# A change to a kernel

A Trainium2 kernel in raw Bass. Each change is traced through the code before it is run; then its result is given, and at the end why.

## The inputs

From the reference program:

~~~python
D_MODEL = 1024
BATCH = 1
SEQ = 512
DEPTH = 2
NORM_EPS = 1e-6
N_BUCKETS = 32
MAX_DISTANCE = 128
N_ATTN_HEADS = 8
SSM_HEADS = 8
SSM_HEAD_DIM = 64
SSM_D_INNER = SSM_HEADS * SSM_HEAD_DIM
SSM_GROUPS = 2
SSM_STATE = 128
SSM_CONV = 4
SSM_CHUNK = 128
SSM_CONV_CH = SSM_D_INNER + 2 * SSM_GROUPS * SSM_STATE
DSA_HEADS = N_ATTN_HEADS
DSA_HEAD_DIM = 64
IDX_HEADS = 4
IDX_DIM = 64
DSA_TOPK = 256
DSA_Q_BLOCK = 128
EVEN_SPLITS = (SSM_D_INNER, SSM_CONV_CH, SSM_HEADS, DSA_HEADS * DSA_HEAD_DIM, DSA_HEAD_DIM, DSA_HEAD_DIM, IDX_HEADS * IDX_DIM, IDX_DIM, IDX_HEADS)
EVEN_COLS = sum(EVEN_SPLITS)
EVEN_MIX = SSM_D_INNER + DSA_HEADS * DSA_HEAD_DIM
NSA_HEADS = N_ATTN_HEADS
NSA_KV_GROUPS = 2
NSA_HEAD_DIM = 128
NSA_KV_DIM = NSA_KV_GROUPS * NSA_HEAD_DIM
CMP_BLOCK = 32
CMP_STRIDE = 16
SEL_BLOCK = 64
SEL_TOPN = 16
WINDOW = 512
NSA_Q_BLOCK = 32
ODD_SPLITS = (NSA_HEADS * NSA_HEAD_DIM,) + (NSA_KV_DIM,) * 6 + (3 * NSA_HEADS,)
ODD_COLS = sum(ODD_SPLITS)
~~~

The reference program's inputs, by name, type and shape:

~~~text
x: float32 [1, 512, 1024]
rel_bias: float32 [32, 8]
attn_norm: float32 [2, 1024]
ffn_norm: float32 [2, 1024]
even_w_in: float32 [1, 1024, 2508]
even_conv_w: float32 [1, 4, 1024]
even_conv_b: float32 [1, 1024]
even_dt_bias: float32 [1, 8]
even_a_log: float32 [1, 8]
even_d_skip: float32 [1, 8]
even_ssm_norm: float32 [1, 512]
even_q_norm: float32 [1, 64]
even_k_norm: float32 [1, 64]
even_w_out: float32 [1, 1024, 1024]
odd_w_in: float32 [1, 1024, 2584]
odd_q_norm: float32 [1, 128]
odd_kc_norm: float32 [1, 128]
odd_ks_norm: float32 [1, 128]
odd_kw_norm: float32 [1, 128]
odd_cmp_pos_k: float32 [1, 32, 128]
odd_cmp_pos_v: float32 [1, 32, 128]
odd_cmp_k_w1: float32 [1, 4096, 128]
odd_cmp_k_w2: float32 [1, 128, 128]
odd_cmp_v_w1: float32 [1, 4096, 128]
odd_cmp_v_w2: float32 [1, 128, 128]
odd_w_out: float32 [1, 1024, 1024]
moe_router_group: float32 [2, 1024, 4]
moe_router_expert: float32 [2, 4, 1024, 8]
moe_w_gate: float32 [2, 32, 1024, 512]
moe_w_up: float32 [2, 32, 1024, 512]
moe_w_down: float32 [2, 32, 512, 1024]
~~~

## The kernel

This version passes the check below. Parts that the changes do not touch are left out, as marked.

~~~python
from contextlib import ExitStack, contextmanager
import numpy as np
import concourse.bass as bass
from concourse import mybir
F32 = mybir.dt.float32
BF16 = mybir.dt.bfloat16
I32 = mybir.dt.int32
ALU = mybir.AluOpType
ACT = mybir.ActivationFunctionType
AX = mybir.AxisListType
P = 128
SEQ, DM = 512, 1024
NT = SEQ // P
KD = DM // P
EPS = 1e-6
NEG = -1e30
CLAMP = 1e20
TAKEN = -3e38
NB, HEADS = 32, 8
BIAS_W = 2 * SEQ
TW = SEQ + P * (NT - 1)
SH, SD, SN, SG = 8, 64, 128, 2
DI = SH * SD
XBC = DI + 2 * SG * SN
CT = XBC // P
TAPS = 4
HD = 64
IH, ID = 4, 64
TOPK = min(256, SEQ // 4)
# ... lines 30 to 37 left out
O_DT, O_K, O_V = IH, IH + SH, IH + SH + HD
TOK = O_V + HD
EVEN_COLS = C_IW + IH
OG, OD = 2, 128
HPG = HEADS // OG
CB, CS = 32, 16
NC = (SEQ - CB) // CS + 1
# ... lines 45 to 49 left out
MG, EPG = 4, 8
# ... lines 51 to 53 left out
CAP = 64
# ... lines 55 to 66 left out
O_HT = O_X + NT * DM
O_ROWS = O_HT + KD * SEQ
# ... lines 69 to 85 left out
class Chain:
# ... lines 87 to 98 left out
    def enter(self, i, per_trip):
        self.term, self.start, self.per = i * per_trip, self.n, per_trip
    def leave(self, trips):
        assert self.n - self.start == self.per, (self.n - self.start, self.per)
        self.n, self.term = self.start + trips * self.per, None
COUNTS_ON = {
# ... lines 105 to 115 stand in the diff
    "m_cnt": ("ix_mm", 12), "m_routed": ("selm", 3),
}
def past(name):
# ... lines 119 to 122 left out
    def sb(self, name, shape, dt=F32):
        return self.ctx.enter_context(self.nc.sbuf_tensor(name, shape, dt))
# ... lines 125 to 131 left out
def split(ap, *dims):
    names = "abcd"[:len(dims)]
    return ap.rearrange(f"p ({' '.join(names)}) -> p {' '.join(names)}", **dict(zip(names, dims)))
def build(nc, ins, out):
    ctx = ExitStack()
    with ctx:
        ctx.enter_context(nc.allow_non_contiguous_dma(reason="small parameters, channels onto partitions"))
        env = Env(nc, ctx)
        sb, S = env.sb, env.s
        dram = lambda name, shape: nc.dram_tensor(name, shape, F32, kind="Internal").ap()
        arena = sb("arena", [P, ARENA])
        bank = [ctx.enter_context(nc.psum_tensor(f"bank{n}", [P, 512], F32)) for n in range(8)]
        def at(off, *dims):
            n = int(np.prod(dims))
            return split(arena[:, off:off + n], *dims) if len(dims) > 1 else arena[:, off:off + n]
        bias_row_d = dram("bias_row_d", [HEADS, BIAS_W])
        y_d = [dram(f"y_d{n}", [2 * NA, 512]) for n in range(2)]
        ident = sb("ident", [P, P])
        identb = sb("identb", [P, P], BF16)
        ones = sb("ones", [P, P])
        tri = sb("tri", [P, P])
# ... lines 153 to 179 left out
        hT = at(O_HT, KD, SEQ)
# ... lines 181 to 206 left out
        def turn_pe(pe, tag, src, ready, then=None):
# ... lines 208 to 222 left out
        def turn_evac(eng, tag, dst, i, half):
# ... lines 224 to 226 left out
            ins_ = nc.vector.tensor_copy(d, b) if half else nc.scalar.activation(d, b, ACT.Copy)
# ... lines 228 to 231 left out
        TILE_PAIRS = ((0, NT - 1), tuple(range(1, NT - 1)))
        TILES = [i for pair in TILE_PAIRS for i in pair]
        score_bank = [bank[0], bank[1], bank[6], bank[7]]
        class Attention:
# ... lines 236 to 266 left out
                eng.wait_ge(self.sem(f"copied_{u['copy']}"), u["copied"])
# ... lines 268 to 277 left out
                    if "src" in u and u["tile"] == i:
# ... lines 279 to 290 left out
            def turn(self, pe, u):
# ... lines 292 to 294 left out
                if "m" in u:
                    pe.wait_ge(self.sem("ex"), u["a"] + 1)
                    for kt, w in self.tiles(u):
                        mm = nc.tensor.transpose(b[0:w, kt * P:(kt + 1) * P],
# ... lines 299 to 304 stand in the diff
            def values(self, pe, u):
                self.copied(pe, u)
                if u["b"] == 0:
# ... lines 308 to 326 left out
            def copy_out(self, eng, u):
# ... lines 328 to 336 left out
                ins_ = nc.scalar.activation(d, s_, ACT.Copy) if u["copy"] == "act" else nc.vector.tensor_copy(d, s_)
                ins_.then_inc(self.sem(f"copied_{u['copy']}"), 1)
# ... lines 339 to 350 left out
            def dve(self, dve, link):
                N = len(self.seq)
                for t in range(N + 5):
                    if t < N and "m" in self.seq[t]:
# ... lines 355 to 359 left out
                        ins_ = nc.vector.tensor_tensor_reduce(
                            out=self.p[:, u["a"] % 4, 0:L], in0=score_bank[u["a"] % 4][:, 0:L], in1=u["bias"],
                            scale=-1.0, scalar=3e38, op0=ALU.add, op1=ALU.min, accum_out=negm)
                        if u.get("clamp"):
                            link(ins_)
                            ins_ = nc.vector.tensor_scalar(negm, negm, CLAMP, None, ALU.min)
# ... lines 366 to 480 left out
        def mix_turn_out(eng, nt, i, half):
# ... lines 482 to 484 left out
            ins_ = nc.vector.tensor_copy(d, b) if half else nc.scalar.activation(d, b, ACT.Copy)
# ... lines 486 to 500 left out
        T = at(e0, HEADS, TW); e0 += HEADS * TW
        xbcT = at(e0, CT, SEQ + TAPS - 1)
        xtok = at(e0, NT, DI)
        btok = at(e0 + NT * DI, NT, SG * SN)
        state = at(e0 + NT * (DI + SG * SN), DI)
        y_t = at(e0 + NT * (DI + SG * SN) + DI, DI)
        e0 += CT * (SEQ + TAPS - 1)
        O_XBCS = e0
        xbcS = at(e0, CT, SEQ); e0 += CT * SEQ
        z = at(e0, NT, DI); e0 += NT * DI
        O_QROWS = e0
        qrows = at(e0, NT, HEADS * HD); e0 += NT * HEADS * HD
        eqT = at(e0, 4, SEQ); e0 += 4 * SEQ
        k2 = at(e0, SEQ); e0 += 2 * SEQ
        kvd = at(e0, NT, TOK); e0 += NT * TOK
        selm = split(arena[:, e0:e0 + NT * SEQ // 2].bitcast(BF16), NT, SEQ); e0 += NT * SEQ // 2
        O_SCORE = e0
        score = at(e0, NT - 1, SEQ); e0 += (NT - 1) * SEQ
        iqT = at(e0, 2, SEQ); ik2 = at(e0 + 2 * SEQ, SEQ); e0 += 4 * SEQ
        O_EW = e0
# ... lines 521 to 533 stand in the diff
        yjunk = at(O_SS + 3584, DI)
        e_wo = [hT, at(2 * EW + KD * 512, KD, 512)]
        relu = at(O_ROWS, 4, SEQ)
        rows_m = at(O_ROWS, 2, NT, DI)
        mixT = at(2 * EW, KD, SEQ)
        table = at(O_QROWS, BIAS_W)
        brow = at(O_QROWS + BIAS_W, BIAS_W)
        relb = sb("relb", [NB + 1, HEADS])
        conv_w = sb("conv_w", [P, TAPS, CT])
        conv_b = sb("conv_b", [P, CT])
        dt_bias = sb("dt_bias", [P, SH]); a_log = sb("a_log", [P, SH]); d_skip = sb("d_skip", [P, SH])
        head_gain = sb("head_gain", [P, 2])
# ... lines 546 to 552 stand in the diff
        EV_CHUNKS = [[(C_IQ, EVEN_COLS - C_IQ)], [(C_XBC, 512)], [(C_XBC + 512, 512)], [(C_Z, DI)], [(C_Q, HEADS * HD)]]
        W_TOK = IH * ID + ID
        J_IQ, J_IK, J_KV, J_XBC, J_Z, J_Q, J_END = 0, 2, 3, 5, 13, 17, 21
        CHUNK_JOBS = [J_XBC, J_XBC + 4, J_Z, J_Q, J_END]
        SC = [(i, h) for i in range(1, NT) for h in range(IH)]
        def load_chunk(sp, c, chunks, src, bufs, tag, done_jobs):
# ... lines 559 to 562 left out
            for c0, n in chunks[c]:
                sp.dma_start(bufs[c % nbuf][:, :, off:off + n],
                             src[:, c0:c0 + n].rearrange("(k p) c -> p k c", p=P)).then_inc(S(f"{tag}_w{c}"), 16)
                off += n
        def even_sp(sp):
# ... lines 568 to 579 left out
            for k in range(TAPS):
                sp.dma_start(conv_w[:, k, :],
                             ins["even_conv_w"][0, k].rearrange("(c p) -> p c", p=P)).then_inc(S("par_in"), 16)
            for t_, name in ((dt_bias, "even_dt_bias"), (a_log, "even_a_log"), (d_skip, "even_d_skip")):
                sp.dma_start(t_[:], bcast_rows(ins[name][0], SH)).then_inc(S("par_in"), 16)
            for n, name in enumerate(("even_q_norm", "even_k_norm")):
                for half in range(2):
                    sp.dma_start(head_gain[half * HD:(half + 1) * HD, n:n + 1],
                                 ins[name][0].rearrange("(p c) -> p c", c=1)).then_inc(S("par_in"), 16)
            sp.wait_ge(S("brow"), 2)
            sp.dma_start(bias_row_d, brow[0:HEADS, :]).then_inc(S("bias_out"), 16)
            sp.wait_ge(S("bias_out"), 16)
            load_bias(sp, "T_in0")
            for c in range(2, 5):
                load_chunk(sp, c, EV_CHUNKS, w_in, ew, "ep", CHUNK_JOBS)
            sp.wait_ge(S("ep_mm"), J_Q)
            sp.dma_start(ssm_gain, bcast_rows(ins["even_ssm_norm"][0], DI)).then_inc(S("ssm_gain_in"), 16)
# ... lines 597 to 603 stand in the diff
            sp.dma_start(T, src).then_inc(S(done), 16)
        def even_pe(pe):
# ... lines 606 to 608 left out
            def job(n, mms):
                if n >= 4:
                    pe.wait_ge(S("ep_ev"), n - 3)
                for mm_args in mms:
                    for k in range(KD):
                        o, l, r = mm_args(k)
                        mm = nc.tensor.matmul(o, l, r, start=(k == 0), stop=(k == KD - 1))
                mm.then_inc(S("ep_mm"), 1)
            def channels(n, w, c0, hTk=hT):
                b = bank[n % 4]
                job(n, [lambda k: (b[:, :], w[:, k, c0:c0 + P], hT[:, k, :])])
            def tokens(n, w, tiles, cols):
                b = bank[n % 4]
                job(n, [lambda k, i=i, s=s: (b[:, s * cols:(s + 1) * cols], hT[:, k, i * P:(i + 1) * P], w[:, k, 0:cols])
                        for s, i in enumerate(tiles)])
# ... lines 624 to 640 left out
            for j in range(2):
                b2 = bank[(J_KV + j) % 4]
                job(J_KV + j, [lambda k, i=2 * j + t_, t_=t_: (b2[:, t_ * TOK:(t_ + 1) * TOK], hT[:, k, i * P:(i + 1) * P],
                                                              ew[0][:, k, W_TOK:W_TOK + TOK]) for t_ in range(2)])
            def index_scores(i):
                if i == 1:
                    pe.wait_ge(S("ep_ev"), J_IK + 1)
                    pe.wait_ge(S("brow"), 2)
                for h in range(IH):
                    u = (i - 1) * IH + h
                    if u >= 4:
                        pe.wait_ge(S("ix_relu"), u - 3)
                    L, r = (i + 1) * P, slice((h % 2) * ID, (h % 2 + 1) * ID)
                    nc.tensor.matmul(bank[4 + u % 4][:, 0:L], iqT[r, h // 2, i * P:(i + 1) * P], ik2[r, 0:L],
                                     start=True, stop=True).then_inc(S("ix_mm"), 1)
            for c in range(2):
                pe.wait_ge(S(f"ep_w{1 + c}"), 16)
                for j in range(4):
# ... lines 659 to 751 stand in the diff
                turn_evac(act, "n0", hT, i, 0)
            for half in range(2):
                act.wait_ge(S("bias_mm"), half + 1)
                nc.scalar.activation(brow[0:HEADS, half * 512:(half + 1) * 512], bank[4 + half][0:HEADS, :],
                                     ACT.Copy).then_inc(S("brow"), 1)
            def ev(n, dst, src, scale=1.0):
                act.wait_ge(S("ep_mm"), n + 1)
                return nc.scalar.activation(dst, src, ACT.Copy)
            for j in range(2):
                ev(J_IQ + j, iqT[:, j, :], bank[J_IQ + j][:, :]).then_inc(S("ep_ev"), 1)
            ev(J_IK, ik2, bank[J_IK % 4][:, :]).then_inc(S("ep_ev"), 1)
            for j in range(2):
                n = J_KV + j
                ev(n, kvd[:, 2 * j:2 * j + 2, :], split(bank[n % 4][:, 0:2 * TOK], 2, TOK)).then_inc(S("ep_ev"), 1)
            turned(act, "n0")
            def score_relus(i):
                for h in range(IH):
# ... lines 769 to 772 left out
                    nc.scalar.activation(relu[:, u % 4, 0:L], bank[4 + u % 4][:, 0:L], ACT.Relu,
                                         scale=float(ID * IH) ** -0.5).then_inc(S("ix_relu"), 1)
            act.wait_ge(S("pads"), 1)
            for c in range(CT):
# ... lines 777 to 779 left out
                ev(n, xbcT[:, c, TAPS - 1:], bank[n % 4][:, :]).then_inc(S("ep_ev"), 1)
                if c == 0:
                    act.wait_ge(S("par_in"), 16 * 12)
                    act.wait_ge(S("bias_out"), 16)
                if c >= 2:
                    act.wait_ge(S("conv"), c - 1)
                act.wait_ge(S("ep_ev"), n + 1)
# ... lines 787 to 798 stand in the diff
                for c in range(2 * i, 2 * i + 2):
                    act.wait_ge(S("conv"), c + 1)
# ... lines 801 to 838 stand in the diff
            steps = 0
            def c(ins_):
                nonlocal steps
                steps += 1
                ins_.then_inc(S("pool_const"), 1)
            g_ = nc.gpsimd
            c(g_.memset(ident[:], 0.0)); c(g_.memset(ones[:], 1.0)); c(g_.memset(onesb[:], 1.0)); c(g_.memset(tri[:], 1.0))
# ... lines 846 to 869 left out
            pool.wait_ge(S("par_in"), 16 * 12)
            g_.tensor_scalar(head_gain[:, 0:1], head_gain[:, 0:1], HD ** -0.5, None, ALU.mult).then_inc(S("hgain"), 1)
            sums = 0
            for c in range(CT):
                pool.wait_ge(S("taps"), TAPS * (c + 1))
                for k in range(1, TAPS):
                    ins_ = g_.tensor_tensor(xbcS[:, c, :], xbcS[:, c, :], tap[c % 2][:, k - 1, :], ALU.add)
                    if k < TAPS - 1:
                        sums += 1
                        ins_.then_inc(S("tap_sum"), 1)
                        pool.wait_ge(S("tap_sum"), sums)
                ins_.then_inc(S("conv"), 1)
            def head_norm(n, sums):
                pool.wait_ge(S("ssq"), n + 1)
                g_.tensor_scalar(sums, sums, 1.0 / HD, EPS, ALU.mult, ALU.add).then_inc(S("ssq_ms"), 1)
# ... lines 885 to 897 stand in the diff
        def even_dve(dve, link):
            v_ = nc.vector
            for i in range(NT):
# ... lines 901 to 906 stand in the diff
                sc = score[:, i - 1, 0:L]
# ... lines 908 to 1016 stand in the diff
            return ap.rearrange("p a b -> p (a b)")
        def even_weigh(a, pool, u):
            return nc.gpsimd.tensor_tensor(a.coef[:, u["m"] % 4, :], a.sums[:, u["m"] % 4, :], minus1[:, 0:2], ALU.pow)
        def even_finish(a, dve, link, u):
            o = rows_m[:, 1, u["i"], u["j"] * 2 * HD:(u["j"] + 1) * 2 * HD]
            return nc.vector.tensor_tensor(split(o, 2, HD), split(bank[4 + u["m"] % 2][:, 0:2 * HD], 2, HD),
# ... lines 1023 to 1030 stand in the diff
                r = slice(q * HD, (q + 1) * HD)
                units.append(dict(L=L, D=HD, paired=True, q=eqT[r, j, i * P:(i + 1) * P], k=k2[r, 0:L], bias=tile_bias(2 * j + q, i),
                                  v=lambda kt: kvd[:, kt, O_V:O_V + HD], copy=("act", "dve")[q]))
                if i:
                    units[q]["mask"] = selm[:, i, 0:L]
            return units
# ... lines 1037 to 1045 stand in the diff
        oqT = at(o0, HEADS, SEQ); o0 += HEADS * SEQ
        O_KROWS = o0
        krows = at(o0, 2, NT, OKV); o0 += 2 * NT * OKV
# ... lines 1049 to 1054 left out
        blk = [at(o0 + q * OG * CB * NC, CB, OG * NC) for q in range(2)]
# ... lines 1056 to 1102 left out
        def odd_pe(pe):
# ... lines 1104 to 1112 left out
            def tokens(n, w, i, cols):
                job(n, [(bank[n % 4][:, 0:cols], lambda k: hT[:, k, i * P:(i + 1) * P], lambda k: w[:, k, 0:cols])])
# ... lines 1115 to 1280 left out
            def scale_queries(half):
                dve.wait_ge(S("oss_rstd"), past("oss_rstd") + 2 + half)
                for i in range(NT):
                    q_ = split(rows[:, i, half * 512:(half + 1) * 512], 4, OD)
                    v_.tensor_tensor(q_, q_, heads_bc(oss[:, i, 4 * half:4 * half + 4], OD), ALU.mult).then_inc(S("oq_n"), 1)
# ... lines 1286 to 1854 left out
~~~

## The check

Each version is built for the chip and then run in the instruction-level simulator with its race detector on. The run must end, and the outputs must be finite and agree with the reference within bounds. A version can fail by a data race, a semaphore race, a deadlock, NaN or inf, wrong values, a read of memory that it has not written, or a refusal by the build. The simulator fills memory that was never written with NaN and refuses most reads of bytes that still belong to an earlier tile. The race detector takes semaphore waits and drains, with what follows from them, as order. Queue order serves between TensorE's matmuls and transposes, except in the row-tile case below; on another engine it does not order a compute instruction's write after an earlier compute instruction's read, whatever the distance. It also counts as data races, when nothing orders them, two engines on one PSUM bank and 32-partition quadrant, reads included; two matmuls from different row tiles of one tiling mode into one bank and quadrant; and two Pool instructions in which different Q7 cores both read or both write the same 16 partitions, the cores being counted from each operand's start partition. A wait on an engine's compute instruction covers its earlier compute instructions. Most reads of SBUF or PSUM bytes last written under another tensor's name are refused, padding included.

## Change 1, to the kernel above

~~~diff
--- before.py
+++ after.py
@@ -105,11 +105,11 @@
     "T_in1": ("T_in0", 16), "opar_in": ("par_in", 192), "op_ev": ("ep_ev", 21), "op_mm": ("ep_mm", 21),
     "op_w0": ("ep_w0", 16), "op_w1": ("ep_w1", 16), "op_w2": ("ep_w2", 16), "op_w3": ("ep_w3", 16),
     "op_w4": ("ep_w4", 16), "op_w5": ("ep_wkv", 32), "oo_add": ("eo_add", 8), "oo_mm": ("eo_mm", 8),
-    "oo_w0": ("eo_w0", 16), "oo_w1": ("eo_w1", 16), "blk": ("seg", 8), "c_hid": ("cb_mm", 4),
-    "c_rows": ("abc_mm", 8), "cw1_in0": ("table_in", 32), "cw1_in1": ("ssm_gain_in", 16), "gl_exp": ("eac", 1),
+    "oo_w0": ("eo_w0", 16), "oo_w1": ("eo_w1", 16), "blk": ("cbm", 4), "c_hid": ("cb_mm", 4),
+    "c_rows": ("abc_mm", 8), "cw1_in0": ("table_in", 32), "cw1_in1": ("ssm_gain_in", 16), "gl_exp": ("eac", 3),
     "hid_c": ("decay", 8), "kcT": ("z_silu", 4), "kc_ms": ("y_ms", 4), "kc_n": ("dA", 1), "kc_raw": ("a_exp", 1),
     "kc_rstd": ("y_rstd", 4), "kc_ss": ("acum", 1), "kc_turned": ("acum_mm", 1), "ok_n": ("mt", 8),
-    "ok_out": ("tok_out", 8), "ok_turned": ("tok_turned", 8), "oq_n": ("qn", 4), "oq_out": ("qk_out", 5),
+    "ok_out": ("tok_out", 6), "ok_turned": ("tok_turned", 6), "oq_n": ("qn", 4), "oq_out": ("qk_out", 5),
     "oq_turned": ("qk_turned", 5), "oss": ("ssq", 5), "oss_ms": ("ssq_ms", 5), "oss_rstd": ("ssq_rstd", 5),
     "qscale": ("hgain", 1),
     "m_rw": ("bias_out", 16), "m_rmm": ("bias_mm", 2), "m_oh": ("conv", 8),
@@ -299,6 +299,8 @@
                                                  self.p[:, u["a"] % 4, kt * P:kt * P + w], ident[:])
                 else:
                     self.finished(pe, u["needs"])
+                    if u["ready"]:
+                        pe.wait_ge(*u["ready"])
                     for k in range(4):
                         mm = nc.tensor.transpose(b[:, k * P:(k + 1) * P], u["src"][:, k * P:(k + 1) * P], ident[:])
                 mm.then_inc(self.sem("tr"), 1)
@@ -521,13 +523,13 @@
         ew = [at(e0, KD, 512), at(e0 + KD * 512, KD, 512)]
         assert e0 + 2 * KD * 512 + SEQ <= RING * EW, e0
         O_SS = O_EW + KD * 512
-        seg = at(O_SS, SG, 4, P)
+        seg = [at(O_SS, SG, 4, P), at(O_SCORE + (NT - 1) * SEQ, SG, 4, P)]
         cbm = at(O_SS + 1024, SG, P)
         xdt = at(O_SS + 1280, DI)
         xw = at(O_SS + 1792, DI)
         y2 = at(O_SS + 2304, DI)
         ssm_gain = at(O_SS + 2816, DI)
-        krn = at(O_SS + 3328, NT, P)
+        krn = at(O_SCORE + (NT - 1) * SEQ + 1024, NT, P)
         junk = at(O_ROWS + NT * DI, NT, DI)
         kjunk = at(O_SS + 3328, NT, HD)
         tap = [at(O_ROWS + NT * DI, TAPS - 1, SEQ), at(O_QROWS, TAPS - 1, SEQ)]
@@ -546,7 +548,7 @@
         m8 = sb("m8", [P, 8])
         dt = sb("dt", [P, NT, SH]); dt_e = sb("dt_e", [P, NT, SH]); dA = sb("dA", [P, NT, SH])
         acum = sb("acum", [P, NT, SH]); eac = sb("eac", [P, NT, SH])
-        alast = sb("alast", [P, SH]); cdecay = sb("cdecay", [P, SH]); to_end = sb("to_end", [P, SH])
+        alast = sb("alast", [P, NT, SH]); cdecay = sb("cdecay", [P, NT, SH]); to_end = sb("to_end", [P, NT, SH])
         ssq = sb("ssq", [P, NT, HEADS + 1])
         ssg = sb("ssg", [P, 2])
         w_in = ins["even_w_in"][0]
@@ -597,7 +599,6 @@
             sp.wait_ge(S("ep_mm"), J_END)
             sp.dma_start(e_wo[0], ins["even_w_out"][0, :, 0:512].rearrange("(k p) c -> p k c", p=P)).then_inc(S("eo_w0"), 16)
             sp.wait_ge(S("ssm_row"), NT)
-            sp.wait_ge(S("qk_turned"), 1)
             sp.dma_start(e_wo[1], ins["even_w_out"][0, :, 512:1024].rearrange("(k p) c -> p k c", p=P)).then_inc(S("eo_w1"), 16)
         def load_bias(sp, done):
             src = bass.AP(bias_row_d.tensor, 0, [[1, P], [BIAS_W, HEADS], [1, TW]])
@@ -659,93 +660,121 @@
                     if c == 0 and j < NT - 1:
                         index_scores(j + 1)
                     channels(J_XBC + 4 * c + j, ew[(1 + c) % 2], j * P)
-            pe.wait_ge(S("ep_w3"), 16)
-            for i in range(NT):
-                tokens(J_Z + i, ew[1], (i,), DI)
-            pe.wait_ge(S("ep_ev"), J_Q)
-            pe.wait_ge(S("dA"), 1)
-            for i in range(NT):
-                mm = nc.tensor.matmul(bank[3][:, i * SH:(i + 1) * SH], tri[:], dA[:, i, :], start=True, stop=True)
-            mm.then_inc(S("acum_mm"), 1)
-            pe.wait_ge(S("silu"), CT)
-            def ssm_first(i):
-                sl = slice(i * P, (i + 1) * P)
-                if i >= 1:
-                    pe.wait_ge(S("seg"), 2 * i)
-                    pe.wait_ge(S("cbm"), i)
+            def decays(i):
+                pe.wait_ge(S("seg"), 2 * i)
                 for g in range(SG):
                     for h in range(4):
                         mm = nc.tensor.matmul(bank[6 + g][:, h * P:(h + 1) * P],
                                               dA[:, i, 4 * g + h:4 * g + h + 1].broadcast_to((P, P)), tri[:],
                                               start=True, stop=True)
                     mm.then_inc(S("abc_mm"), 1)
-                if i == 0:
-                    pe.wait_ge(S("acum"), 1)
+            def products(i):
+                if i >= 1:
+                    pe.wait_ge(S("cbm"), i)
                 for g in range(SG):
-                    mm = nc.tensor.matmul(bank[3][:, g * P:(g + 1) * P], xbcS[:, 4 + g, sl], xbcS[:, 6 + g, sl],
-                                          start=True, stop=True)
+                    mm = nc.tensor.matmul(bank[3][:, g * P:(g + 1) * P], xbcS[:, 4 + g, i * P:(i + 1) * P],
+                                          xbcS[:, 6 + g, i * P:(i + 1) * P], start=True, stop=True)
                 mm.then_inc(S("cb_mm"), 1)
+            def queries(i):
+                b = q_bank(i)
+                if i in (0, 1):
+                    pe.wait_ge(S("tok_out"), (2, 4)[i])
+                else:
+                    pe.wait_ge(*((S("tok_out"), 5) if i == 2 else (S("sq"), 3)))
+                for k in range(KD):
+                    mm = nc.tensor.matmul(b[:, :], hT[:, k, i * P:(i + 1) * P], ew[0][:, k, :],
+                                          start=(k == 0), stop=(k == KD - 1))
+                mm.then_inc(S("ep_mm"), 1)
+            pe.wait_ge(S("dA"), 1)
+            pe.wait_ge(S("ix_relu"), len(SC))
+            for n, t_ in enumerate((tri, ones)):
+                mm = nc.tensor.matmul(bank[4][:, n * NT * SH:(n + 1) * NT * SH], t_[:], dA[:].rearrange("p i h -> p (i h)"),
+                                      start=True, stop=True)
+            mm.then_inc(S("acum_mm"), 1)
+            decays(0)
+            pe.wait_ge(S("ep_w3"), 16)
+            for i in range(NT):
+                tokens(J_Z + i, ew[1], (i,), DI)
+            pe.wait_ge(S("ep_ev"), J_Q)
+            pe.wait_ge(S("silu"), CT)
+            pe.wait_ge(S("acum"), 1)
+            for i in range(NT):
+                for j in range(4):
+                    mm = nc.tensor.transpose(x_bank[i][:, j * P:(j + 1) * P], xbcS[:, j, i * P:(i + 1) * P], ident[:])
+                mm.then_inc(S("tok_turned"), 1)
+            for pair in range(2):
+                if pair:
+                    products(0)
+                    pe.wait_ge(S("tok_out"), 1)
+                for i in range(2):
+                    for g in range(SG):
+                        mm = nc.tensor.transpose(b_bank[pair][:, (2 * i + g) * P:(2 * i + g + 1) * P],
+                                                 xbcS[:, 4 + g, (2 * pair + i) * P:(2 * pair + i + 1) * P], ident[:])
+                mm.then_inc(S("tok_turned"), 1)
+            pe.wait_ge(S("ep_w4"), 16)
+            queries(0)
+            for i in range(NT):
+                if i < NT - 1:
+                    queries(i + 1)
                 if i >= 1:
                     pe.wait_ge(S("state"), i)
+                    pe.wait_ge(S("sq"), 2)
                     for g in range(SG):
-                        mm = nc.tensor.matmul(bank[1][:, g * 256:(g + 1) * 256], xbcS[:, 6 + g, sl],
+                        mm = nc.tensor.matmul(bank[1][:, g * 256:(g + 1) * 256], xbcS[:, 6 + g, i * P:(i + 1) * P],
                                               state[:, g * 256:(g + 1) * 256], start=True, stop=True)
                     mm.then_inc(S("yoff_mm"), 1)
-            def ssm_second(i):
                 if i < NT - 1:
                     pe.wait_ge(S("xw"), i + 1)
+                    pe.wait_ge(S("tok_out"), 6)
                     for g in range(SG):
                         mm = nc.tensor.matmul(bank[2][:, g * 256:(g + 1) * 256], btok[:, i, g * P:(g + 1) * P],
                                               xw[:, g * 256:(g + 1) * 256], start=True, stop=True)
                     mm.then_inc(S("st_mm"), 1)
+                    decays(i + 1)
+                    products(i + 1)
                 for g in range(SG):
                     pe.wait_ge(S("mt"), 2 * i + g + 1)
                     for h in range(4):
                         hh = 4 * g + h
-                        mm = nc.tensor.matmul(bank[0][:, hh * SD:(hh + 1) * SD], seg[:, g, h, :],
+                        mm = nc.tensor.matmul(bank[0][:, hh * SD:(hh + 1) * SD], seg[i % 2][:, g, h, :],
                                               xdt[:, hh * SD:(hh + 1) * SD], start=True, stop=True)
                 mm.then_inc(S("yd_mm"), 1)
-            ssm_first(0)
-            for i in range(NT):
+                if i == NT - 1:
+                    pe.wait_ge(S("kn"), 2)
+                    for t_ in range(NT):
+                        mm = nc.tensor.transpose(bank[6][:, t_ * P:(t_ + 1) * P], krn[:, t_, :], ident[:])
+                    mm.then_inc(S("qk_turned"), 1)
                 if i >= 1:
-                    pe.wait_ge(S("tok_out"), 2 * i)
-                for j in range(4):
-                    mm = nc.tensor.transpose(bank[4][:, j * P:(j + 1) * P], xbcS[:, j, i * P:(i + 1) * P], ident[:])
-                mm.then_inc(S("tok_turned"), 1)
-                for g in range(SG):
-                    mm = nc.tensor.transpose(bank[5][:, g * P:(g + 1) * P], xbcS[:, 4 + g, i * P:(i + 1) * P], ident[:])
-                mm.then_inc(S("tok_turned"), 1)
-            pe.wait_ge(S("ep_w4"), 16)
-            for i in range(NT):
-                if i >= 1:
-                    ssm_first(i)
-                if i == 0:
-                    pe.wait_ge(S("tok_out"), 2 * NT)
-                if i >= 2:
-                    pe.wait_ge(S("sq"), i)
-                for k in range(KD):
-                    mm = nc.tensor.matmul(bank[4 + i % 2][:, :], hT[:, k, i * P:(i + 1) * P], ew[0][:, k, :],
-                                          start=(k == 0), stop=(k == KD - 1))
-                mm.then_inc(S("ep_mm"), 1)
-                ssm_second(i)
-            pe.wait_ge(S("y_gated"), NT)
-            pe.wait_ge(S("kn"), 2)
-            for i in range(NT):
-                mm = nc.tensor.transpose(bank[0][:, i * P:(i + 1) * P], krn[:, i, :], ident[:])
-            mm.then_inc(S("qk_turned"), 1)
-            for i in range(NT):
-                pe.wait_ge(S("qn"), i + 1)
-                if i >= 2:
-                    pe.wait_ge(S("qk_out"), i)
-                for j in range(4):
-                    mm = nc.tensor.transpose(bank[1 + i % 2][:, j * P:(j + 1) * P], qrows[:, i, j * P:(j + 1) * P], ident[:])
-                mm.then_inc(S("qk_turned"), 1)
+                    turn_queries(pe, i - 1)
+            turn_queries(pe, NT - 1)
             pe.wait_ge(S("qk_out"), NT + 1)
             pe.wait_ge(S("T_in0"), 16)
             pe.wait_ge(S("selm"), NT - 1)
-            pe.wait_ge(S("ssm_row"), NT)
             even_att.pe(pe)
             outproj_pe(pe, even_att, "eo", mixT, e_wo, 0)
+        x_bank = [bank[0], bank[1], bank[2], bank[4]]
+        b_bank = [bank[5], bank[0]]
+        def turn_bank(i):
+            return bank[7] if i == NT - 1 else bank[5]
+        def turn_count(i):
+            return i + 1 if i < 2 else i + 2
+        def q_bank(i):
+            return (bank[1], bank[4], bank[5], bank[4])[i]
+        def turn_queries(pe, i):
+            pe.wait_ge(S("qn"), i + 1)
+            if i == 0:
+                pe.wait_ge(S("sq"), 4)
+            elif i < NT - 1:
+                pe.wait_ge(S("qk_out"), i)
+            for j in range(4):
+                mm = nc.tensor.transpose(turn_bank(i)[:, j * P:(j + 1) * P], qrows[:, i, j * P:(j + 1) * P], ident[:])
+            mm.then_inc(S("qk_turned"), 1)
+        def softplus(act):
+            act.wait_ge(S("dt_abs"), 1)
+            nc.scalar.activation(dt_e[:], dt_e[:], ACT.Exp, scale=-1.0).then_inc(S("dt_exp"), 1)
+            nc.scalar.activation(a_log[:], a_log[:], ACT.Exp).then_inc(S("a_exp"), 1)
+            act.wait_ge(S("dt_exp"), 1)
+            nc.scalar.activation(dt_e[:], dt_e[:], ACT.Ln, bias=1.0).then_inc(S("dt_ln"), 1)
         def even_act(act):
             norm_act(act, "n0", lambda e, i: e.wait_ge(S("x_in"), 16 * NT))
             for i in range(NT):
@@ -787,12 +816,8 @@
                 for k in range(TAPS):
                     nc.scalar.activation(tap[c % 2][:, k - 1, :] if k else xbcS[:, c, :], xbcT[:, c, k:k + SEQ], ACT.Copy,
                                          scale=conv_w[:, k, c:c + 1]).then_inc(S("taps"), 1)
-            def softplus():
-                act.wait_ge(S("dt_abs"), 1)
-                nc.scalar.activation(dt_e[:], dt_e[:], ACT.Exp, scale=-1.0).then_inc(S("dt_exp"), 1)
-                nc.scalar.activation(a_log[:], a_log[:], ACT.Exp).then_inc(S("a_exp"), 1)
-                act.wait_ge(S("dt_exp"), 1)
-                nc.scalar.activation(dt_e[:], dt_e[:], ACT.Ln, bias=1.0).then_inc(S("dt_ln"), 1)
+                if c == CT // 2:
+                    softplus(act)
             for i in range(NT):
                 n = J_Z + i
                 ev(n, z[:, i, :], bank[n % 4][:, :]).then_inc(S("ep_ev"), 1)
@@ -801,38 +826,55 @@
                     nc.scalar.activation(xbcS[:, c, :], xbcS[:, c, :], ACT.Silu, bias=conv_b[:, c:c + 1]).then_inc(S("silu"), 1)
                 act.wait_ge(S("ep_ev"), n + 1)
                 nc.scalar.activation(z[:, i, :], z[:, i, :], ACT.Silu).then_inc(S("z_silu"), 1)
-                if i == 1:
-                    softplus()
-            for i in range(NT):
-                act.wait_ge(S("tok_turned"), 2 * i + 1)
-                nc.scalar.activation(xtok[:, i, :], bank[4][:, :], ACT.Copy).then_inc(S("tok_out"), 1)
-                act.wait_ge(S("tok_turned"), 2 * i + 2)
-                nc.scalar.activation(btok[:, i, :], bank[5][:, 0:SG * SN], ACT.Copy).then_inc(S("tok_out"), 1)
+            act.wait_ge(S("acum"), 1)
+            nc.scalar.activation(eac[:], acum[:], ACT.Exp).then_inc(S("eac"), 1)
+            nc.scalar.activation(cdecay[:], alast[:], ACT.Exp).then_inc(S("eac"), 1)
+            nc.scalar.activation(to_end[:], to_end[:], ACT.Exp).then_inc(S("eac"), 1)
+            for i in range(NT):
+                act.wait_ge(S("tok_turned"), i + 1)
+                nc.scalar.activation(xtok[:, i, :], x_bank[i][:, :], ACT.Copy).then_inc(S("tok_out"), 1)
+            for pair in range(2):
+                act.wait_ge(S("tok_turned"), NT + pair + 1)
+                nc.scalar.activation(btok[:, 2 * pair:2 * pair + 2, :], split(b_bank[pair][:, :], 2, SG * SN), ACT.Copy).then_inc(S("tok_out"), 1)
             act.wait_ge(S("ep_ev"), J_Q)
             nc.scalar.activation(kjunk, kvd[:, :, O_K:O_K + HD], ACT.Square).then_inc(S("sq"), 1)
-            act.wait_ge(S("acum"), 1)
-            nc.scalar.activation(eac[:], acum[:], ACT.Exp).then_inc(S("eac"), 1)
-            for i in range(NT):
-                act.wait_ge(S("alast"), i + 1)
-                nc.scalar.activation(to_end[:], to_end[:], ACT.Exp).then_inc(S("ends"), 1)
-                nc.scalar.activation(cdecay[:], alast[:], ACT.Exp).then_inc(S("ends"), 1)
+            def decays(i):
+                if i >= 2:
+                    act.wait_ge(S("yd_mm"), i - 1)
                 for g in range(SG):
+                    act.wait_ge(S("abc_mm"), 2 * i + g + 1)
+                    for h in range(4):
+                        hh = 4 * g + h
+                        ins_ = nc.scalar.activation(seg[i % 2][:, g, h, :], bank[6 + g][:, h * P:(h + 1) * P], ACT.Relu,
+                                                    bias=acum[:, i, hh:hh + 1], scale=-1.0)
+                    ins_.then_inc(S("seg"), 1)
                     act.wait_ge(S("seg"), 2 * i + g + 1)
-                    nc.scalar.activation(seg[:, g], seg[:, g], ACT.Exp).then_inc(S("decay"), 1)
+                    nc.scalar.activation(seg[i % 2][:, g], seg[i % 2][:, g], ACT.Exp, scale=-1.0).then_inc(S("decay"), 1)
+            def queries(i):
                 act.wait_ge(S("ep_mm"), J_Q + i + 1)
-                nc.scalar.activation(qrows[:, i, :], bank[4 + i % 2][:, :], ACT.Copy).then_inc(S("ep_ev"), 1)
-                nc.scalar.activation(junk[:, i, :], bank[4 + i % 2][:, :], ACT.Square).then_inc(S("sq"), 1)
+                nc.scalar.activation(qrows[:, i, :], q_bank(i)[:, :], ACT.Copy).then_inc(S("ep_ev"), 1)
+                nc.scalar.activation(junk[:, i, :], q_bank(i)[:, :], ACT.Square).then_inc(S("sq"), 1)
+            def turned_queries(i):
+                act.wait_ge(S("qk_turned"), turn_count(i))
+                nc.scalar.activation(eqT[:, :, i * P:(i + 1) * P], split(turn_bank(i)[:, :], 4, P), ACT.Copy,
+                                     scale=head_gain[:, 0:1]).then_inc(S("qk_out"), 1)
+            decays(0)
+            queries(0)
+            act.wait_ge(S("hgain"), 1)
+            for i in range(NT):
+                if i < NT - 1:
+                    queries(i + 1)
+                    decays(i + 1)
+                if i >= 2:
+                    turned_queries(i - 2)
                 act.wait_ge(S("y_gated"), i + 1)
                 for g in range(SG):
                     nc.scalar.activation(yjunk[:, g * 256:(g + 1) * 256], y_t[:, g * 256:(g + 1) * 256], ACT.Square,
                                          accum_out=ssg[:, g:g + 1]).then_inc(S("y_sq"), 1)
-            act.wait_ge(S("qk_turned"), 1)
-            act.wait_ge(S("hgain"), 1)
-            nc.scalar.activation(k2, bank[0][:, :], ACT.Copy, scale=head_gain[:, 1:2]).then_inc(S("qk_out"), 1)
-            for i in range(NT):
-                act.wait_ge(S("qk_turned"), i + 2)
-                nc.scalar.activation(eqT[:, :, i * P:(i + 1) * P], split(bank[1 + i % 2][:, :], 4, P), ACT.Copy,
-                                     scale=head_gain[:, 0:1]).then_inc(S("qk_out"), 1)
+            act.wait_ge(S("qk_turned"), 3)
+            nc.scalar.activation(k2, bank[6][:, :], ACT.Copy, scale=head_gain[:, 1:2]).then_inc(S("qk_out"), 1)
+            for i in range(2, NT):
+                turned_queries(i)
             even_att.act(act)
             outproj_act(act, "eo", 0)
         def even_pool(pool):
@@ -885,13 +927,13 @@
                 pool.wait_ge(S("ssq_ms"), n + 1)
                 half = split(nhalf[:, 0:sums.shape[1] * sums.shape[2]], sums.shape[1], sums.shape[2])
                 g_.tensor_tensor(sums, sums, half, ALU.pow).then_inc(S("ssq_rstd"), 1)
-            for i in range(NT):
+            head_norm(0, ssq[:, :, HEADS:])
+            for i in range(NT):
+                head_norm(i + 1, ssq[:, i:i + 1, 0:HEADS])
                 pool.wait_ge(S("y_sq"), 2 * i + 2)
                 g_.tensor_scalar(ssg[:], ssg[:], 1.0 / (DI // SG), EPS, ALU.mult, ALU.add).then_inc(S("y_ms"), 1)
                 pool.wait_ge(S("y_ms"), i + 1)
                 g_.tensor_tensor(ssg[:], ssg[:], nhalf[:, 0:2], ALU.pow).then_inc(S("y_rstd"), 1)
-                head_norm(i, ssq[:, i - 1:i, 0:HEADS] if i else ssq[:, :, HEADS:])
-            head_norm(NT, ssq[:, NT - 1:NT, 0:HEADS])
             even_att.pool(pool)
         def heads_bc(ap, w):
             return ap.unsqueeze(2).broadcast_to((P, ap.shape[1], w))
@@ -901,6 +943,10 @@
                 norm_row(dve, "n0", i)
             norm_turns(dve, "n0")
             dve.wait_ge(S("ep_ev"), J_KV + 2)
+            dve.wait_ge(S("par_in"), 16 * 12)
+            link(v_.tensor_tensor(dt[:], kvd[:, :, O_DT:O_DT + SH], dt_bias[:].unsqueeze(1).broadcast_to((P, NT, SH)), ALU.add))
+            link(v_.tensor_scalar(dt_e[:], dt[:], -1.0, None, ALU.mult))
+            v_.tensor_tensor(dt_e[:], dt_e[:], dt[:], ALU.max).then_inc(S("dt_abs"), 1)
             for u, (i, h) in enumerate(SC):
                 L = (i + 1) * P
                 dve.wait_ge(S("ix_relu"), u + 1)
@@ -908,109 +954,97 @@
                 v_.scalar_tensor_tensor(sc, relu[:, u % 4, 0:L], kvd[:, i, h:h + 1],
                                         score_base[:, SEQ - L:] if h == 0 else sc, ALU.mult, ALU.add).then_inc(S("ix_acc"), 1)
                 dve.wait_ge(S("ix_acc"), u + 1)
-            def take(sc, n):
-                with dve.Fori(0, n // 16) as r:
-                    link.enter(r, 4)
-                    for _ in range(2):
-                        link(v_.max(m8[:], sc))
-                        link(v_.match_replace(sc, m8[:], sc, TAKEN))
-                    link.leave(n // 16)
-            def raw_dt():
-                dve.wait_ge(S("ep_ev"), J_Z)
-                dve.wait_ge(S("par_in"), 16 * 12)
-                link(v_.tensor_tensor(dt[:], kvd[:, :, O_DT:O_DT + SH], dt_bias[:].unsqueeze(1).broadcast_to((P, NT, SH)), ALU.add))
-                link(v_.tensor_scalar(dt_e[:], dt[:], -1.0, None, ALU.mult))
-                v_.tensor_tensor(dt_e[:], dt_e[:], dt[:], ALU.max).then_inc(S("dt_abs"), 1)
-            for i in range(1, NT):
+            def take(i):
                 L = (i + 1) * P
                 sc = score[:, i - 1, 0:L]
-                take(sc, TOPK // 2)
-                if i == NT - 1:
-                    raw_dt()
-                take(sc, TOPK - TOPK // 2)
+                for _ in range(TOPK // 8):
+                    link(v_.max(m8[:], sc))
+                    link(v_.match_replace(sc, m8[:], sc, TAKEN))
                 v_.tensor_scalar(selm[:, i, 0:L], sc, TAKEN / 2, NEG, ALU.is_gt, ALU.mult).then_inc(S("selm"), 1)
+            take(1)
+            dve.wait_ge(S("dt_ln"), 1)
+            link(v_.scalar_tensor_tensor(dt[:], dt[:], 0.0, dt_e[:], ALU.max, ALU.add))
+            dve.wait_ge(S("a_exp"), 1)
+            v_.scalar_tensor_tensor(dA[:], dt[:], -1.0, a_log[:].unsqueeze(1).broadcast_to((P, NT, SH)),
+                                    ALU.mult, ALU.mult).then_inc(S("dA"), 1)
+            take(2)
+            dve.wait_ge(S("acum_mm"), 1)
+            sums = split(bank[4][:, 0:2 * NT * SH], 2, NT, SH)
+            link(v_.tensor_copy(acum[:], sums[:, 0]))
+            link(v_.tensor_copy(alast[:], sums[:, 1]))
+            v_.tensor_tensor(to_end[:], alast[:], acum[:], ALU.subtract).then_inc(S("acum"), 1)
+            take(3)
             def key_sums():
                 dve.wait_ge(S("sq"), 1)
                 v_.tensor_reduce(ssq[:, :, HEADS:HEADS + 1], kjunk, AX.X, ALU.add).then_inc(S("ssq"), 1)
             def query_sums(i):
                 dve.wait_ge(S("sq"), i + 2)
                 v_.tensor_reduce(ssq[:, i, 0:HEADS], split(junk[:, i, :], HEADS, HD), AX.X, ALU.add).then_inc(S("ssq"), 1)
-            dve.wait_ge(S("dt_ln"), 1)
-            link(v_.scalar_tensor_tensor(dt[:], dt[:], 0.0, dt_e[:], ALU.max, ALU.add))
-            dve.wait_ge(S("a_exp"), 1)
-            v_.scalar_tensor_tensor(dA[:], dt[:], -1.0, a_log[:].unsqueeze(1).broadcast_to((P, NT, SH)),
-                                    ALU.mult, ALU.mult).then_inc(S("dA"), 1)
-            dve.wait_ge(S("acum_mm"), 1)
-            v_.tensor_copy(acum[:], split(bank[3][:, 0:NT * SH], NT, SH)).then_inc(S("acum"), 1)
-            dve.wait_ge(S("acum"), 1)
+            def scale_keys():
+                dve.wait_ge(S("ssq_rstd"), 1)
+                for q in range(2):
+                    v_.tensor_tensor(krn[:, :, q * HD:(q + 1) * HD], kvd[:, :, O_K:O_K + HD],
+                                     ssq[:, :, HEADS:HEADS + 1].broadcast_to((P, NT, HD)), ALU.mult).then_inc(S("kn"), 1)
+            def scale_queries(i):
+                dve.wait_ge(S("ssq_rstd"), i + 2)
+                q_ = split(qrows[:, i, :], HEADS, HD)
+                v_.tensor_tensor(q_, q_, heads_bc(ssq[:, i, 0:HEADS], HD), ALU.mult).then_inc(S("qn"), 1)
+            def ssm_row(i):
+                dve.wait_ge(S("y_rstd"), i + 1)
+                for g in range(SG):
+                    cs = slice(g * 256, (g + 1) * 256)
+                    ins_ = v_.scalar_tensor_tensor(rows_m[:, 0, i, cs], y_t[:, cs], ssg[:, g:g + 1], ssm_gain[:, cs],
+                                                   ALU.mult, ALU.mult)
+                ins_.then_inc(S("ssm_row"), 1)
+            def per_head(ap):
+                return split(ap, SH, SD)
+            dve.wait_ge(S("eac"), 3)
+            link(v_.tensor_tensor(to_end[:], to_end[:], dt[:], ALU.mult))
             dve.wait_ge(S("ssm_gain_in"), 16)
             dve.wait_ge(S("ep_mm"), J_Q)
             for i in range(NT):
-                for g in range(SG):
-                    dve.wait_ge(S("abc_mm"), 2 * i + g + 1)
-                    link(v_.tensor_copy(alast[:, 4 * g:4 * g + 4], split(bank[6 + g][:, :], 4, P)[:, :, P - 1]))
-                v_.tensor_tensor(to_end[:], alast[:], acum[:, i, :], ALU.subtract).then_inc(S("alast"), 1)
-                if i >= 1:
-                    dve.wait_ge(S("yd_mm"), i)
-                for g in range(SG):
-                    for h in range(4):
-                        hh = 4 * g + h
-                        ins_ = v_.tensor_scalar(seg[:, g, h, :], bank[6 + g][:, h * P:(h + 1) * P],
-                                                acum[:, i, hh:hh + 1], 0.0, ALU.subtract, ALU.min)
-                    ins_.then_inc(S("seg"), 1)
                 dve.wait_ge(S("cb_mm"), i + 1)
                 v_.tensor_tensor(cbm, split(bank[3][:, 0:SG * P], SG, P), tri[:].unsqueeze(1).broadcast_to((P, SG, P)),
                                  ALU.mult).then_inc(S("cbm"), 1)
-                dve.wait_ge(S("tok_out"), 2 * i + 1)
-                link(v_.tensor_tensor(split(xdt, SH, SD), split(xtok[:, i, :], SH, SD), heads_bc(dt[:, i, :], SD), ALU.mult))
-                dve.wait_ge(S("ends"), 2 * i + 2)
+                dve.wait_ge(S("tok_out"), i + 1)
+                link(v_.tensor_tensor(per_head(xdt), per_head(xtok[:, i, :]), heads_bc(dt[:, i, :], SD), ALU.mult))
                 if i < NT - 1:
-                    if i >= 1:
-                        dve.wait_ge(S("st_mm"), i)
-                    v_.tensor_tensor(split(xw, SH, SD), split(xdt, SH, SD), heads_bc(to_end[:], SD), ALU.mult).then_inc(S("xw"), 1)
+                    v_.tensor_tensor(per_head(xw), per_head(xtok[:, i, :]), heads_bc(to_end[:, i, :], SD), ALU.mult).then_inc(S("xw"), 1)
+                dve.wait_ge(S("cbm"), i + 1)
                 for g in range(SG):
                     dve.wait_ge(S("decay"), 2 * i + g + 1)
-                    dve.wait_ge(S("cbm"), i + 1)
-                    v_.tensor_tensor(seg[:, g], seg[:, g], cbm[:, g:g + 1, :].broadcast_to((P, 4, P)), ALU.mult).then_inc(S("mt"), 1)
-                link(v_.tensor_tensor(split(y2, SH, SD), split(xtok[:, i, :], SH, SD), heads_bc(d_skip[:], SD), ALU.mult))
+                    sg_ = seg[i % 2][:, g]
+                    v_.tensor_tensor(sg_, sg_, cbm[:, g:g + 1, :].broadcast_to((P, 4, P)), ALU.mult).then_inc(S("mt"), 1)
                 if i >= 1:
-                    dve.wait_ge(S("eac"), 1)
+                    ssm_row(i - 1)
+                link(v_.tensor_tensor(per_head(y2), per_head(xtok[:, i, :]), heads_bc(d_skip[:], SD), ALU.mult))
+                if i >= 1:
                     dve.wait_ge(S("yoff_mm"), i)
                     dve.wait_ge(S("ssm_row"), i)
-                    link(v_.tensor_tensor(split(y_t, SH, SD), split(bank[1][:, :], SH, SD), heads_bc(eac[:, i, :], SD), ALU.mult))
+                    link(v_.tensor_tensor(per_head(y_t), per_head(bank[1][:, :]), heads_bc(eac[:, i, :], SD), ALU.mult))
                     link(v_.tensor_tensor(y2, y2, y_t, ALU.add))
                 if i < NT - 1:
                     dve.wait_ge(S("st_mm"), i + 1)
                     if i == 0:
                         v_.tensor_copy(state, bank[2][:, :]).then_inc(S("state"), 1)
                     else:
-                        link(v_.tensor_tensor(split(state, SH, SD), split(state, SH, SD), heads_bc(cdecay[:], SD), ALU.mult))
+                        link(v_.tensor_tensor(per_head(state), per_head(state), heads_bc(cdecay[:, i, :], SD), ALU.mult))
                         v_.tensor_tensor(state, state, bank[2][:, :], ALU.add).then_inc(S("state"), 1)
                 if i == 0:
                     key_sums()
-                else:
-                    query_sums(i - 1)
+                query_sums(i)
+                if i == 1:
+                    scale_keys()
+                if i >= 1:
+                    scale_queries(i - 1)
                 dve.wait_ge(S("z_silu"), i + 1)
-                dve.wait_ge(S("eac"), 1)
                 dve.wait_ge(S("yd_mm"), i + 1)
                 link(v_.tensor_tensor(y2, y2, bank[0][:, :], ALU.add))
                 v_.tensor_tensor(y_t, y2, z[:, i, :], ALU.mult).then_inc(S("y_gated"), 1)
-                dve.wait_ge(S("y_rstd"), i + 1)
-                for g in range(SG):
-                    cs = slice(g * 256, (g + 1) * 256)
-                    ins_ = v_.scalar_tensor_tensor(rows_m[:, 0, i, cs], y_t[:, cs], ssg[:, g:g + 1], ssm_gain[:, cs],
-                                                   ALU.mult, ALU.mult)
-                ins_.then_inc(S("ssm_row"), 1)
-            query_sums(NT - 1)
-            dve.wait_ge(S("ssq_rstd"), 1)
-            for q in range(2):
-                v_.tensor_tensor(krn[:, :, q * HD:(q + 1) * HD], kvd[:, :, O_K:O_K + HD],
-                                 ssq[:, :, HEADS:HEADS + 1].broadcast_to((P, NT, HD)), ALU.mult).then_inc(S("kn"), 1)
-            for i in range(NT):
-                dve.wait_ge(S("ssq_rstd"), i + 2)
-                q_ = split(qrows[:, i, :], HEADS, HD)
-                v_.tensor_tensor(q_, q_, heads_bc(ssq[:, i, 0:HEADS], HD), ALU.mult).then_inc(S("qn"), 1)
+            scale_queries(NT - 1)
+            ssm_row(NT - 1)
             dve.wait_ge(S("T_in0"), 16)
+            dve.wait_ge(S("ssm_row"), NT)
             even_att.dve(dve, link)
             outproj_dve(dve, "eo", 0)
         def flat(ap):
@@ -1023,8 +1057,9 @@
                                            a.coef[:, u["m"] % 4, :].unsqueeze(2).broadcast_to((P, 2, HD)), ALU.mult)
         def tile_bias(h, i):
             return T[:, h, ::-1][:, SEQ - P - i * P:SEQ]
-        def mix_turn(tile, half, src, dst, needs, copy):
-            return dict(tile=tile, src=src, dst=dst[:, 4 * half:4 * half + 4, tile * P:(tile + 1) * P], needs=needs, copy=copy)
+        def mix_turn(tile, half, src, dst, needs, copy, ready=None):
+            return dict(tile=tile, src=src, dst=dst[:, 4 * half:4 * half + 4, tile * P:(tile + 1) * P], needs=needs, copy=copy,
+                        ready=ready)
         def even_branches(i, j):
             L, units = (i + 1) * P, []
             for q in range(2):
@@ -1037,9 +1072,9 @@
         E_ORDER = [(i, j) for pair in TILE_PAIRS for j in range(HEADS // 2) for i in pair]
         def even_turn(i, half):
             return mix_turn(i, half, rows_m[:, half, i, :], mixT, len(E_ORDER) // 2 * (1 if i in TILE_PAIRS[0] else 2) - 1 if half else -1,
-                            ("act", "dve")[i % 2])
+                            ("act", "dve")[i % 2], None if half else (S("ssm_row"), NT))
         even_att = Attention("ea", E_ORDER, even_branches,
-                             {-1: [even_turn(i, 0) for i in range(NT)], 10: [even_turn(TILES[0], 1)], 11: [even_turn(TILES[1], 1)],
+                             {**{2 + i: [even_turn(i, 0)] for i in range(NT)}, 10: [even_turn(TILES[0], 1)], 11: [even_turn(TILES[1], 1)],
                               "tail": [even_turn(i, 1) for i in TILES[2:]]},
                              2 * EW + 2 * KD * 512, even_weigh, even_finish)
         o0 = HEADS * TW
~~~

### Trace

1. Inventory, in the diff's order.
- COUNTS_ON: `blk` moves to ("cbm", 4), `gl_exp` to ("eac", 3), `ok_out` and `ok_turned` to 6.
- `turn`: an optional wait on `u["ready"]`.
- Layout: `seg` becomes two buffers, the second over iqT; `krn` goes over ik2. `alast`, `cdecay`, `to_end` gain a tile dimension.
- SP: the `qk_turned` wait before `e_wo[1]` goes.
- PE: one acum matmul pair in bank 4; new `decays`, `products`, `queries`, `turn_queries`; x transposes in banks 0,1,2,4, b in 5,0; the `ssm_row` wait goes.
- ACT: softplus at c=4; decays move here from DVE; copies reordered.
- Pool: head_norm first in each trip.
- DVE: dt early, unrolled `take`, per-tile decay vectors, sums and scalings moved, an `ssm_row` wait before attention.
- Turns: keys 2..5, ready on ssm_row.

2. Do the new final counts hold? tok_turned: 4 x + 2 b = 6. tok_out: 6. eac: 3. cbm: 4. abc_mm: 2·4 = 8. cb_mm: products(0) plus 1..3 = 4. decay 8, mt 8, acum 1, acum_mm 1. qk_turned: 4 query turns + 1 key = 5. qk_out: 5. ssq: key + 4 = 5. ep_mm, ep_ev: 17 + 4 = 21. All equal the table. `cbm` has one incrementing engine, DVE, as old `seg` had. `ends` and `alast` have no waiter left in the printed text.

3. Arena offsets, relative to T's start: T 7168, xbcT to 11288, xbcS 15384, z 17432, qrows 19480, eqT 21528, k2 22552, kvd (TOK=140) 23112, selm 24136, score 25672, iqT/ik2 27720, ew[0] 31816, ew[1] 35912. seg[1] is 25672..26696, krn 26696..27208: disjoint and inside iqT/ik2. The index matmuls read there, but ACT evacuated all twelve (`ix_relu`) before its decays, and DVE took all twelve before krn. Closed.
seg[0], cbm, xdt, kjunk lie in ew[1]; its last readers are the z jobs. ACT waits ep_mm 17 in `ev`, DVE waits `ep_mm, J_Q`. Closed.

4. Does softplus at c=4 deadlock? DVE issues dt_abs after ep_ev 5 and par_in, before its ix_acc loop; ACT has done ep_ev 5 before the conv loop. dA then comes after take(1), and PE needs it only after all channel jobs. No cycle. a_log is loaded: ACT waited par_in at c=0.

5. Acum. PE waits dA 1 and ix_relu 12, so bank 4 is free. tri gives columns 0:32, ones 32:64. Each has start=True; the Trainium skill's PSUM page says this clears bits, not data, so the first result survives. `ones` is ordered before PE through Pool conv, ACT softplus, DVE dA. `split(...,2,NT,SH)` matches order (i h). The ones product is the chunk total, so alast − acum is right. DVE links each copy. Bank 4 is reused only after `wait_ge(S("acum"), 1)`.

6. Is the decay value unchanged? The bank holds acum_l in every row. Relu(−acum_l + acum_m) = −min(acum_l − acum_m, 0); Exp with scale −1 restores the old value. ACT waits `seg` 2i+g+1 before the in-place Exp, which covers the four Relus. For to_end, exp·dt multiplies xtok: equal to xdt·exp.

7. Banks.
- z jobs 13..16: banks 1,2,3,0, waits ep_ev 10..13; all evacuated at ep_ev 17 before the x turns.
- b pair 1 in bank 0 follows tok_out 1.
- queries: bank 1 after tok_out 2; bank 4 after tok_out 4; bank 5 after tok_out 5; bank 4 again after sq 3, which is kjunk, q0, q1, so q1 has left.
- yoff in bank 1: sq 2 means q0 has left; at i=2, state 2 follows DVE's linked read of bank 1. i=3 likewise.
- st in bank 2: tok_out 6, then xw 2 covers DVE's earlier copy of bank 2.
- bank 3: products(i) waits cbm i. Banks 6/7: decays(i) waits seg 2i.
- - bank 0: yd at i waits mt 2i+1, which follows DVE's bank 0 read of trip i−1; at i=0, the st step has also waited tok_out 6, b's copy from bank 0.

Every reuse has a wait.

8. The tail banks. krn turns into bank 6 and query 3 into bank 7 at the end; mt 7 and 8 follow decay 7 and 8, so ACT has left both. turn 0 in bank 5 waits sq 4 (q2 out); turns 1 and 2 wait qk_out 1 and 2. ACT's order is q0, q1, k2, q2, q3, and PE's counts are 1, 2, key 3, 4, 5; `turn_count` gives 1,2,4,5.

9. Cycle test over the loop.
Trip 0: PE queries(1), xw 1, decays(1) on seg 2, products(1) on cbm 1, mt 1–2, yd 1. ACT: queries(1), decays(1), then y_gated 1. DVE: needs sq 1 and 2, both earlier. Pool: ssq 1, 2, then y_sq 2.
Trip 1: PE turn_queries(0) needs qn 1; DVE gives it after yoff_mm 1, st_mm 2, ssq_rstd 2, all earlier. ssm_row(0) needs y_rstd 1, from Pool trip 0.
Trip 3: PE needs kn 2 (DVE trip 1), qn 3 and qk_out 2; ACT gives the latter before its y_gated 4 wait. yd 4 is issued before those. DVE's last scaling needs ssq_rstd 5, which Pool does before y_sq 8. No cycle.

10. WAR cases.
- seg[i%2] by ACT: yd_mm i−1 is chunk i−2's reader.
- xdt, xw: DVE waited yd_mm and st_mm of the prior trip.
- y_t: `ssm_row` i wait, and y_rstd covers ACT's Square.
- y2: rewritten after ssm_row(i−1)'s y_rstd wait, which follows y_gated.
- ssg: ACT's next write waits y_gated, issued after ssm_row reads ssg.
- state: rewritten after yoff_mm i.
- cbm: links lie between.
- m8 and sc in `take`: each step linked.

11. PE no longer waits ssm_row before attention. Does bank 0 race? DVE's last bank 0 read precedes scale_queries(3); PE waited qn 4. Attention scratch over y2 or ssm_gain is written by DVE after its `ssm_row` wait, and ACT's work follows DVE's maxima. Of the rows_m turns, the half-0 ones get `ready`. The turns' mixT copies may cover score, seg[1], krn: selm 3 and PE's own earlier reads precede.

12. e_wo[1] at 2*EW+4096: EW's value is left out. The assert needs RING*EW ≥ 36424 plus the start offset. With RING 3, EW ≥ 12142, so the buffer begins beyond krn's end at 27208; seg[0], ew[0] and the DVE buffers are covered by ssm_row NT and J_END. Only a smaller EW would reach krn, and no line shows it. How the attention class places turns at keys 2..5 is partly left out too; the dict shape is the same as key 10's.

13. Weighing: counts, banks and cycles close. The riskiest access is seg[1] and krn over iqT/ik2 together with the dropped SP wait; ssm_row NT and the offsets close it as far as they are printed. The forecast is a pass, with residual risk in the hidden turn scheduling and EW.

Verdict before the run: it passes the check (chance of passing: 82 in 100).

### Result

The version passed the check. It also gave the right result on a Trainium2 chip.

## Why change 1 passed

A near version failed with a data race:

~~~text
PsumBankConflict: PSUM bank conflict (core 0): PE WRITE(bank2) and the earlier Activation READ(bank2) both use PSUM bank 2, partitions 0-31, and nothing orders them: the earlier instruction is Activation instruction #137 and engine PE is only synchronized with Activation instructions through #124.
Prior Instruction I-4610 : ACT Activation wait:S[hgain]>=1 out=[dt.float32@arena_set+21528:[[49152, 128], [1, 512]]] in=[dt.float32@bank2_set:[[512, 128], [1, 512]], 0, dt.float32@head_gain_set+1:[[2, 128], [1, 1]], 0] func=ActivationFunctionType.Copy  update:S[qk_out]++1
[cut]
~~~

From that version to this one (the hunks that bear on the fault; 2 others are left out):

~~~diff
--- before.py
+++ after.py
@@ -741,8 +740,8 @@
                                               xdt[:, hh * SD:(hh + 1) * SD], start=True, stop=True)
                 mm.then_inc(S("yd_mm"), 1)
-                if i == 1:
+                if i == NT - 1:
                     pe.wait_ge(S("kn"), 2)
                     for t_ in range(NT):
-                        mm = nc.tensor.transpose(turn_bank[0][:, t_ * P:(t_ + 1) * P], krn[:, t_, :], ident[:])
+                        mm = nc.tensor.transpose(bank[6][:, t_ * P:(t_ + 1) * P], krn[:, t_, :], ident[:])
                     mm.then_inc(S("qk_turned"), 1)
                 if i >= 1:
@@ -756,14 +755,18 @@
         x_bank = [bank[0], bank[1], bank[2], bank[4]]
         b_bank = [bank[5], bank[0]]
-        turn_bank = [bank[2], bank[5]]
+        def turn_bank(i):
+            return bank[7] if i == NT - 1 else bank[5]
+        def turn_count(i):
+            return i + 1 if i < 2 else i + 2
         def q_bank(i):
             return (bank[1], bank[4], bank[5], bank[4])[i]
         def turn_queries(pe, i):
             pe.wait_ge(S("qn"), i + 1)
-            pe.wait_ge(S("qk_out"), i)
             if i == 0:
                 pe.wait_ge(S("sq"), 4)
+            elif i < NT - 1:
+                pe.wait_ge(S("qk_out"), i)
             for j in range(4):
-                mm = nc.tensor.transpose(turn_bank[1 - i % 2][:, j * P:(j + 1) * P], qrows[:, i, j * P:(j + 1) * P], ident[:])
+                mm = nc.tensor.transpose(turn_bank(i)[:, j * P:(j + 1) * P], qrows[:, i, j * P:(j + 1) * P], ident[:])
             mm.then_inc(S("qk_turned"), 1)
         def softplus(act):
@@ -853,9 +856,10 @@
                 nc.scalar.activation(junk[:, i, :], q_bank(i)[:, :], ACT.Square).then_inc(S("sq"), 1)
             def turned_queries(i):
-                act.wait_ge(S("qk_turned"), i + 2)
-                nc.scalar.activation(eqT[:, :, i * P:(i + 1) * P], split(turn_bank[1 - i % 2][:, :], 4, P), ACT.Copy,
+                act.wait_ge(S("qk_turned"), turn_count(i))
+                nc.scalar.activation(eqT[:, :, i * P:(i + 1) * P], split(turn_bank(i)[:, :], 4, P), ACT.Copy,
                                      scale=head_gain[:, 0:1]).then_inc(S("qk_out"), 1)
             decays(0)
             queries(0)
+            act.wait_ge(S("hgain"), 1)
             for i in range(NT):
                 if i < NT - 1:
@@ -868,8 +872,6 @@
                     nc.scalar.activation(yjunk[:, g * 256:(g + 1) * 256], y_t[:, g * 256:(g + 1) * 256], ACT.Square,
                                          accum_out=ssg[:, g:g + 1]).then_inc(S("y_sq"), 1)
-                if i == 1:
-                    act.wait_ge(S("qk_turned"), 1)
-                    act.wait_ge(S("hgain"), 1)
-                    nc.scalar.activation(k2, turn_bank[0][:, :], ACT.Copy, scale=head_gain[:, 1:2]).then_inc(S("qk_out"), 1)
+            act.wait_ge(S("qk_turned"), 3)
+            nc.scalar.activation(k2, bank[6][:, :], ACT.Copy, scale=head_gain[:, 1:2]).then_inc(S("qk_out"), 1)
             for i in range(2, NT):
                 turned_queries(i)
~~~

The easiest place to break is the key turn. Its transposes write `bank[6]` at `i == NT - 1`, and ACT empties that bank only after its loop. No `decays` follows them, and `pe.wait_ge(S("qk_out"), NT + 1)` makes PE wait for all five copies before `even_att.pe(pe)`. On entry, bank 6 is free: the products before the turn waited `mt` 7 and 8, which follow ACT's `decay` 7 and 8.

The near version turned the keys at `i == 1` into `turn_bank[0]`, which was bank 2. The message's ACT read has `head_gain_set+1` as scale, updates `qk_out` and writes arena offset 21528, recounted as `k2`: this is the key copy. The message cuts off the PE instruction. It is likely trip 2's state product into `bank[2]`. Before it PE waits `state` 2, `xw` 3 and `tok_out` 6, and none of these follows that copy. The near version's query turn 1, also in bank 2, did wait `qk_out` 1. Now no key or query turn uses bank 2; it still holds an x transpose, whose copy out `tok_out` covers.

The rule comes from the message and the PSUM page: two engines on one bank and quadrant need an order, and a collision there is a hardware error. The new version passed both the simulator and the chip; no chip run of the near one is shown.

The trace in hindsight. Steps 7 and 8 decided it: they walk the banks' reuse in the loop and place the key turn in bank 6 after the last decays. Recounted: `turn_count` gives 1, 2, 4, 5 with the key turn third, and ACT's `qk_out` order is q0, q1, k2, q2, q3. Step 8 closes entry to banks 6 and 7 but not their later reuse; `qk_out` NT + 1 closes that. Step 13 ranked the arena overlays as riskiest, while the near failure lay in the bank of the key turn. Step 12 rested on an unprinted EW and an assumed RING of 3, and on left-out turn scheduling; the pass shows no fault there in this build and does not print the values.

To carry over. When a transpose moves into a loop that reuses PSUM banks, find the next TensorE write to its bank and check that a wait before that write covers the other engine's copy out, not only the waits between the transposes themselves.
